# A change to a kernel

A Trainium2 kernel in raw Bass. Each change is traced through the code before it is run; then its result is given, and at the end why.

## The inputs

From the reference program:

~~~python
D_MODEL = 1024
BATCH = 1
SEQ = 512
DEPTH = 1
RET_HEADS = 8
RET_DK = 64
RET_DV = 128
RET_CHUNK = 128
DIFF_HEADS = 8
DIFF_DK = 64
DIFF_DV = 2 * DIFF_DK
Q_BLOCK = 128
EPS = 1e-6
RET_QK = RET_HEADS * RET_DK
RET_V = RET_HEADS * RET_DV
DIFF_QK = DIFF_HEADS * 2 * DIFF_DK
DIFF_V = DIFF_HEADS * DIFF_DV
IN_SPLITS = (RET_QK, RET_QK, RET_V, RET_V, DIFF_QK, DIFF_QK, DIFF_V, DIFF_V, D_MODEL, D_MODEL)
N_IN = 2 * RET_QK + 2 * RET_V + 2 * DIFF_QK + 2 * DIFF_V + 2 * D_MODEL
D_MIX = D_MODEL
A_HEAD_DIM = 64
A_HEADS = (D_MIX // 2) // A_HEAD_DIM
A_WIDTH = A_HEADS * A_HEAD_DIM
DILATED_PATTERNS = ((128, 1), (512, 4), (2048, 16))
BLOCK = 128
B_HEADS = 8
QK_NOPE_DIM = 64
QK_ROPE_DIM = 32
V_HEAD_DIM = (D_MIX - A_WIDTH) // B_HEADS
B_WIDTH = B_HEADS * V_HEAD_DIM
Q_LORA_RANK = 256
KV_LORA_RANK = 128
ROPE_THETA = 10000.0
REL_BUCKETS = 32
REL_MAX_DISTANCE = 2048
IN_COLS = sum(IN_SPLITS_2)
_drawn_inputs = setup_inputs
def setup_inputs(seed=0):
    out = dict(first_inputs(seed))
    for name, value in second_inputs(seed + 1).items():
        if name != "x":
            out[name + "_2"] = value
    return out
def setup_inputs(seed=0):
    import zlib
    import numpy as np
    out = dict(_drawn_inputs(seed))
    spreads = {}
    factors = {'norm_g': 3.206,
     'ret_norm_g': 8.0,
     'diff_q_norm_g': 8.0,
     'diff_k_norm_g': 8.0,
     'diff_lq1': 200.0,
     'diff_lk1': 53.648,
     'diff_lq2': 8.0,
     'diff_lk2': 8.0,
     'diff_sub_norm_g': 8.0,
     'rel_bias_2': 8.0,
     'norm_gain_2': 6.105,
     'a_q_gain_2': 8.0,
     'a_k_gain_2': 8.0,
     'q_c_gain_2': 8.0,
     'kv_c_gain_2': 8.0,
     'qn_gain_2': 8.0,
     'qr_gain_2': 8.0,
     'kn_gain_2': 8.0,
     'kr_gain_2': 8.0}
    for name, (base, spread) in spreads.items():
        noise = np.random.default_rng([zlib.crc32(name.encode()), seed]).standard_normal(out[name].shape)
        drawn = base * np.exp(spread * noise) if base else spread * noise
        out[name] = __import__('jax').numpy.asarray(drawn.astype(out[name].dtype))
    for name, factor in factors.items():
        out[name] = (out[name] * factor).astype(out[name].dtype)
    return out
~~~

## The kernel

This version passes the check below. Parts that the changes do not touch are left out, as marked.

~~~python
from contextlib import ExitStack
import numpy as np
import concourse.bass as bass
from concourse import mybir
F32 = mybir.dt.float32
F32R = mybir.dt.float32r
I32 = mybir.dt.int32
ALU = mybir.AluOpType
ACT = mybir.ActivationFunctionType
AX = mybir.AxisListType
P = 128
S = 512
D = 1024
TT = S // P
KD = D // P
EPS = 1e-6
MASKED = -1.0e30
RH, RDK, RDV = 8, 64, 128
H, DK, DV = 8, 64, 128
N_IN = 9216
A_W = 512
QL, KVL, ROPE, NOPE = 256, 128, 32, 64
# ... lines 23 to 52 left out
GROUPS = plan()
NG = len(GROUPS)
NK = [g[3] for g in GROUPS]
SLAB0 = [sum(NK[:i]) for i in range(NG)]
GROUP_OF = [g for g in range(NG) for _ in range(NK[g])]
CHUNKS = [(g, k, min(CHUNK, NK[g] - k)) for g in range(NG) for k in range(0, NK[g], CHUNK)]
CHUNK_OF = [c for c, (_, _, n) in enumerate(CHUNKS) for _ in range(n)]
CHUNK_START = [SLAB0[g] + k for g, k, _ in CHUNKS]
# ... lines 61 to 67 stand in the diff
          G_LAYER2: ("x", "h", 24)}
# ... lines 69 to 82 stand in the diff
    lg = np.log1p(-np.exp2(f(-5.0) - np.arange(RH, dtype=f))).astype(f)
    pos = np.arange(P, dtype=f)
    rel = pos[None, :] - pos[:, None]
# ... lines 86 to 97 left out
    count = sum(((dd % r == 0) & (dd // r <= w // r)).astype(int) for w, r in ((128, 1), (512, 4), (2048, 16)))
    valid = (d >= 0) & (count > 0)
    onehot = ((bucket[None] == np.arange(32)[:, None]) & valid[None]).astype(f)
    logc = np.where(valid, np.log(np.maximum(count, 1)), MASKED).astype(f)
# ... lines 102 to 110 left out
def build(nc, a):
    with ExitStack() as ctx:
        def sb(name, shape, dt, scope=ctx):
            return scope.enter_context(nc.sbuf_tensor(name, shape, dt))
# ... lines 115 to 128 left out
        o_sb = sb("o_sb", [P, TT, D], F32)
        with ExitStack() as scope:
            z_sb = sb("z_sb", [P, TT, 3072], F32, scope)
# ... lines 132 to 174 left out
        stat = sb("stat", [P, 64], F32)
        acc = sb("acc", [P, 20], F32)
        rs_a = sb("rs_a", [P, 64], F32)
        rs_b = sb("rs_b", [P, 64], F32)
        rstd = sb("rstd", [P, 64], F32)
# ... lines 180 to 183 left out
        rms = sb("rms", [P, 2, 2, TT], F32)
        k_rope = sb("k_rope", [P, TT, ROPE], F32)
        squares_d = prob[:, 0, :, :]
# ... lines 187 to 202 left out
        z_by_act, z_by_dve, th_ready, th_used = sem("z_by_act"), sem("z_by_dve"), sem("th_ready"), sem("th_used")
        t_ready, t_hi, t_lo = sem("t_ready"), sem("t_hi"), sem("t_lo")
        sq_ready, sq_used, src_ready = sem("sq_ready"), sem("sq_used"), sem("src_ready")
        acc_ready = sem("acc_ready")
        cols_ready, lam_dots, lam_exps, lam_ready = sem("cols_ready"), sem("lam_dots"), sem("lam_exps"), sem("lam_ready")
        row_mm, row_ready, o_normed = sem("row_mm"), sem("row_ready"), sem("o_normed")
# ... lines 209 to 217 left out
        gd_tanh, o_squared = sem("gd_tanh"), sem("o_squared")
        p_t, p_hi, p_lo, o_mm, o_out = sem("p_t"), sem("p_hi"), sem("p_lo"), sem("o_mm"), sem("o_out")
        trig_in, trig, latent = sem("trig_in"), sem("trig"), sem("latent")
        dve_chain, pool_chain = sem("dve_chain"), sem("pool_chain")
        act_evacs = [sum(4 for g in range(n) if BY_ACT[g]) for n in range(NG + 1)]
        dve_evacs = [sum(4 for g in range(n) if not BY_ACT[g]) for n in range(NG + 1)]
        def z_freed(eng, g, t):
            if BY_ACT[g]:
                eng.wait_ge(z_by_act, act_evacs[g] + t + 1)
            else:
                eng.wait_ge(z_by_dve, dve_evacs[g] + t + 1)
# ... lines 229 to 234 left out
        DIFF = dict(n0=0, u0=0, j0=0, heads=H, jobs=H, J=2, e=128)
# ... lines 236 to 299 left out
        def _(sp):
# ... lines 301 to 310 left out
            for half in range(2):
                for t in range(TT):
                    sp.dma_start(x_sb[:, t, 512 * half:512 * half + 512],
                                 a["x"][0, P * t:P * (t + 1), 512 * half:512 * half + 512]).then_inc(x_loaded[half], 16)
# ... lines 315 to 325 left out
            for c in range(2, len(CHUNKS)):
# ... lines 327 to 339 left out
                if g == G_ATT2 + 1 and k == 4:
                    for h in range(H):
                        if h >= 2:
                            sp.wait_ge(s_max, set_count(ATT2, 4 * (h - 1)))
                        else:
                            sp.wait_ge(sq_used, SQUARES)
# ... lines 346 to 349 left out
            for i in range(2):
                for t in range(TT):
                    sp.wait_ge(z_by_dve, dve_evacs[NG - 2 + i] + t + 1)
# ... lines 353 to 356 left out
        def _(act):
            count = {"t": 0, "th": 0, "acc": 0}
# ... lines 359 to 366 left out
            def take(g, t):
                _, _, width, _, kind, arg = GROUPS[g]
                if kind != "gateT":
                    act.wait_ge(z_ready, 4 * g + t + 1)
                if kind == "copy":
                    if g == G_RET_OUT + 2 and t == 0:
                        act.wait_ge(z_by_dve, dve_evacs[G_RET_OUT + 2])
                    if NORMED_INPUT[g]:
                        layer = int(g >= G_LAYER2)
                        act.wait_ge(rms_ready, layer + 1)
                        act.activation((z_ret if g < G_RET else z_sb)[:, t, arg:arg + width], Z[t][:, 0:width], ACT.Copy,
                                       scale=rms[:, layer, 0, t:t + 1]).then_inc(z_by_act, 1)
                    else:
                        act.copy(z_sb[:, t, arg:arg + width], Z[t][:, 0:width]).then_inc(z_by_act, 1)
                elif kind == "copykv":
                    act.copy(m_sb[:, t, arg:arg + width], Z[t][:, 0:width]).then_inc(z_by_act, 1)
                elif kind == "tanh":
                    act.activation(tanh_of(g)[:, t, arg:arg + width], Z[t][:, :], ACT.Tanh,
                                   scale=rms[:, 0, 1, t:t + 1]).then_inc(z_by_act, 1)
                elif kind == "gate_d":
                    if t >= 2:
                        act.wait_ge(z_by_dve, dve_evacs[g] + t - 1)
                    elif g == G_DIFF:
                        act.wait_ge(th_used, 8)
                    else:
                        act.wait_ge(z_by_dve, dve_evacs[G_DIFF] + t + 3)
                    act.activation(tmp[:, t % 2, :], Z[t][:, :], ACT.Tanh,
                                   scale=rms[:, 0, 1, t:t + 1]).then_inc(gd_tanh, 1)
                elif kind in ("gate", "gateT"):
                    if count["th"] >= 2:
                        act.wait_ge(th_used, count["th"] - 1)
                    if kind == "gateT":
                        act.wait_ge(z_by_dve, dve_evacs[g] + t + 1)
                        act.activation(tmp[:, t % 2, :], gateT[:, arg // P + t, :], ACT.Tanh,
                                       scale=0.5).then_inc(th_ready, 1)
                    else:
                        act.activation(tmp[:, t % 2, :], Z[t][:, :], ACT.Tanh,
                                       scale=rms[:, 0, 1, t:t + 1]).then_inc(th_ready, 1)
                    count["th"] += 1
            def turned(dst, gain):
                act.wait_ge(t_ready, count["t"] + 1)
                act.activation(dst, A[count["t"] % 4][:, :], ACT.Copy, scale=gain).then_inc(t_hi, 1)
                count["t"] += 1
            def row_squares(layer):
                for t in range(TT):
                    if layer:
                        act.wait_ge(z_by_dve, dve_evacs[G_LAYER2])
# ... lines 414 to 417 left out
            def retention(stage):
# ... lines 419 to 465 left out
                for p in range(1, pairs + 1) if stage == KD else ():
# ... lines 467 to 473 left out
                    for hh in range(2):
                        h = 2 * (p - 1) + hh
                        act.wait_ge(r_i, 2 * p)
                        act.copy(o_sb[:, :, RDV * h:RDV * (h + 1)],
# ... lines 478 to 482 left out
            def diff_queries(w):
                act.wait_ge(qk_t, 2 * w + 1)
                act.activation(qT_hi[:, w % 2, :], diff_qk_bank(w, 0)[:, :], ACT.Copy,
                               scale=gains(DIFF, w)[0]).then_inc(qk_hi, 1)
            def diff_keys(w):
                act.wait_ge(qk_t, 2 * w + 2)
                act.activation(kT_hi[:, w % 2, :], diff_qk_bank(w, 1)[:, :], ACT.Copy,
                               scale=gains(DIFF, w)[1]).then_inc(qk_hi, 1)
            def diff_values(h):
                if h >= 2:
                    act.wait_ge(o_mm, 4 * (h - 1))
                if h == H // 2:
                    act.wait_ge(z_by_act, act_evacs[G_DIFF0 + 3])
                act.copy(v_slot(v_hi, DIFF, h), v_cols(DIFF, h)).then_inc(v_hi_r, 1)
            def diff():
                N = 4 * H
                for n in range(N + 4):
                    h, i = divmod(n, 4)
# ... lines 501 to 513 left out
                    yield
                    if i in (1, 2) and h + 1 < H:
                        (diff_queries if i == 1 else diff_keys)(h + 1)
                        yield
                    if i == 2 and n >= 6:
                        hd = (n - 6) // 4
                        act.wait_ge(o_mm, 4 * hd + 4)
                        for t in range(TT):
                            c = 32 + H * t + hd
                            act.activation(prob[:, 1, 0, P * t:P * (t + 1)], A[3][:, DV * t:DV * (t + 1)], ACT.Square,
                                           accum_out=stat[:, c:c + 1]).then_inc(o_squared, 1)
                    if i == 1 and 1 <= h < H:
                        diff_values(h)
                    yield
# ... lines 528 to 562 left out
                        p = n // 8 - 1
                        act.wait_ge(head_gated, 2 * p + 2)
                        act.copy(hT_hi[:, p, :], tmp[:, p % 2, :]).then_inc(pair_hi, 1)
# ... lines 566 to 571 stand in the diff
                    for _ in range(diff_due(v + t) - diff_due(v + t - 1)):
                        next(steps)
                    if k == KD - 1:
                        take(g, t)
            act.wait_ge(cols_ready, 1)
            act.activation(cols[:, 35:36], cols_in[:, 35:36], ACT.Copy, scale=DK ** -0.5)
            steps = diff()
            for g in range(NG + 1):
                n = NK[g] if g < NG else 0
                for k in range(0 if g and in_diff(g - 1) else min(n, 2)):
# ... lines 582 to 584 left out
                if g and not in_diff(g - 1):
# ... lines 586 to 594 left out
                if in_diff(g):
                    for k in range(KD):
                        diff_slot(g, k, steps)
                    continue
                if g:
                    if g - 1 == G_LAT:
                        act.wait_ge(z_by_act, act_evacs[g])
                        for t in range(TT):
                            for i, (c0, c1) in enumerate(((0, 256), (256, 384), (384, 416))):
                                act.activation(tmp[:, 0, 0:c1 - c0], z_sb[:, t, Z_CQ + c0:Z_CQ + c1], ACT.Square,
                                               accum_out=acc[:, 8 + 4 * i + t:9 + 4 * i + t]).then_inc(acc_ready, 1)
                                count["acc"] += 1
                                act.wait_ge(acc_ready, 8 + count["acc"])
# ... lines 608 to 627 left out
                for k in range(3, n):
                    hi(SLAB0[g] + k)
                    if g == G_RET and k < KD - 1:
# ... lines 631 to 640 stand in the diff
                        turned(turn_dst[TURNED[g + 1][1]][0][:, k - 4, :], turn_gain(g + 1, k - 4))
                    if g in TURNED and k < 7:
                        turned(dst[:, k + 1, :], turn_gain(g, k + 1))
        @block.gpsimd
        def _(pool):
            chain = [0]
            def link(ins):
                ins.then_inc(pool_chain, 1)
                chain[0] += 1
                pool.wait_ge(pool_chain, chain[0])
            count = {"sq": 0}
# ... lines 652 to 658 left out
            def square(src, width, diff=False):
                q = count["sq"]
                if q >= 2:
                    pool.wait_ge(sq_used, q - 1)
                dst = (squares_d if diff else bias)[:, q % 2, 0:width]
                if len(src.shape) == 3:
                    dst = dst.rearrange("p (t e) -> p t e", t=src.shape[1])
                pool.tensor_tensor(dst, src, src, ALU.mult).then_inc(sq_ready, 1)
                count["sq"] += 1
            def retention(stage):
# ... lines 669 to 681 left out
                if stage == 0:
                    pool.wait_ge(z_by_act, 16)
# ... lines 684 to 697 left out
            def query_square(i):
                t, half = divmod(i, 2)
                square(z_sb[:, t, Z_QLAT + 384 * half:Z_QLAT + 384 * (half + 1)], 384)
            def latent_queries(step):
# ... lines 702 to 704 left out
                half = ROPE // 2
# ... lines 706 to 727 left out
            def diff_bias(h):
                if h >= 2:
                    pool.wait_ge(s_max, 8 * (h - 1))
                else:
                    pool.wait_ge(sq_used, RH + 2 * TT)
                pool.tensor_scalar(bias[:, h % 2, :], dist[:, :], 2.0 ** -h, 0.5, ALU.mult,
                                   ALU.mult).then_inc(bias_r, 1)
            def diff_values(h):
                pool.wait_ge(v_hi_r, h + 1)
                pool.tensor_tensor(v_slot(v_lo, DIFF, h), v_cols(DIFF, h), v_slot(v_hi, DIFF, h),
                                   ALU.subtract).then_inc(v_lo_r, 1)
            def diff():
                N = 4 * H
                for n in range(N + 4):
# ... lines 742 to 747 left out
                    yield
                    if i in (1, 2) and h + 1 < H:
                        yield
                    if i == 2 and h + 1 < H:
                        diff_bias(h + 1)
                    if i == 1 and 1 <= h < H:
                        diff_values(h)
                    yield
# ... lines 756 to 778 left out
                        pool.tensor_tensor(hT_lo[:, p, :], tmp[:, p % 2, :], hT_hi[:, p, :],
                                           ALU.subtract).then_inc(pair_lo, 1)
# ... lines 781 to 792 stand in the diff
                for k in range(0 if g and in_diff(g - 1) else min(n, 3)):
                    lo(SLAB0[g] + k)
# ... lines 795 to 800 left out
                if in_diff(g):
                    for k in range(KD):
                        diff_slot(g, k, steps)
                    continue
                if g and g - 1 == G_ATT2:
                    attention()
                for k in range(3, n):
# ... lines 808 to 816 stand in the diff
                        if g - 1 == 25 and k == 3:
                            pool.wait_ge(latent, 2)
                        c0, t = HEAD_NORM[g - 1], k - 3
                        pool.wait_ge(z_by_act, act_evacs[g - 1] + t + 1)
                        square(z_sb[:, t, c0:c0 + 512], 512)
                    if g - 1 == G_KHEADS and k < 7:
                        t = k - 3
                        pool.wait_ge(z_by_act, act_evacs[g])
                        square(m_sb[:, t, :].rearrange("p (h e) -> p h e", h=H)[:, :, 0:NOPE], 512)
# ... lines 826 to 830 left out
        def _(dve):
            chain = [0]
            def link(ins):
                ins.then_inc(dve_chain, 1)
# ... lines 835 to 841 stand in the diff
                        link(dve.tensor_scalar(w.bitcast(I32), v.bitcast(I32), 1, None, ALU.logical_shift_right))
                        link(dve.tensor_scalar(y.bitcast(I32), w.bitcast(I32), -1.0, RSQRT_MAGIC, ALU.mult, ALU.add))
                    else:
                        link(dve.tensor_tensor(w, y, y, ALU.mult))
                        link(dve.scalar_tensor_tensor(w, w, -0.5, v, ALU.mult, ALU.mult))
                        link(dve.scalar_tensor_tensor(y, w, 1.5, y, ALU.add, ALU.mult))
            def query_norms(part):
                if part == 0:
                    dve.wait_ge(sq_used, count["sq"])
# ... lines 851 to 857 stand in the diff
                dve.scalar_tensor_tensor(dst_lo, A[count["t"] % 4][:, :], gain, dst_hi,
                                         ALU.mult, ALU.subtract).then_inc(t_lo, 1)
                count["t"] += 1
            def row_rms(layer):
                dve.wait_ge(acc_ready, TT * (layer + 1))
                link(dve.tensor_scalar(rs_a[:, 0:TT], acc[:, TT * layer:TT * (layer + 1)], 1.0 / D, EPS,
                                       ALU.mult, ALU.add))
                rsqrt(TT)
                link(dve.tensor_copy(rms[:, layer, 0, :], rstd[:, 0:TT]))
                dve.tensor_scalar(rms[:, layer, 1, :], rstd[:, 0:TT], 0.5, None, ALU.mult).then_inc(rms_ready, 1)
            def sum_squares(out, view):
                dve.wait_ge(sq_ready, count["sq"] + 1)
                dve.tensor_reduce(out, view, AX.X, ALU.add).then_inc(sq_used, 1)
                count["sq"] += 1
            def head_sums(t, buf):
                sum_squares(stat[:, 8 * t:8 * t + 8], buf[:, count["sq"] % 2, :].rearrange("p (h e) -> p h e", h=8))
# ... lines 874 to 888 stand in the diff
                    return
                zt = Z[t][:, :]
                if kind == "gate_d":
                    dve.wait_ge(gd_tanh, arg // 512 * TT + t + 1)
                    if g == G_DIFF and t == 0:
                        dve.wait_ge(t_lo, TURN0[G_RET_OUT] + KD)
                    dve.scalar_tensor_tensor(o_sb[:, t, arg:arg + 512], tmp[:, t % 2, :], 1.0, zt, ALU.add,
                                             ALU.mult).then_inc(z_by_dve, 1)
                    return
                if kind == "gate":
                    count["th"] += 1
                    dve.wait_ge(th_ready, count["th"])
                    if t == 0:
                        dve.wait_ge(o_normed, 4)
                    th = tmp[:, t % 2, :]
                    dve.scalar_tensor_tensor(th, th, 1.0, zt, ALU.add, ALU.mult).then_inc(z_by_dve, 1)
                    dve.wait_ge(z_by_dve, dve_evacs[g] + t + 1)
                    o = o_sb[:, t, arg:arg + 512]
                    dve.scalar_tensor_tensor(o, o, rms[:, 0, 0, t:t + 1], th, ALU.mult, ALU.mult).then_inc(th_used, 1)
                    return
                dve.wait_ge(z_ready, 4 * g + t + 1)
                if kind == "mix":
                    dve.scalar_tensor_tensor(m_sb[:, t, arg:arg + 512], sg_sb[:, t, arg:arg + 512], 1.0, zt,
                                             ALU.add, ALU.mult).then_inc(z_by_dve, 1)
                elif kind == "mixadd":
                    dve.scalar_tensor_tensor(tmp[:, t % 2, :], tanh_of(g)[:, t, arg:arg + 512], 1.0, zt,
                                             ALU.add, ALU.mult).then_inc(z_by_dve, 1)
                    dve.wait_ge(z_by_dve, dve_evacs[g] + t + 1)
                    m = m_sb[:, t, arg:arg + 512]
                    dve.tensor_tensor(m, m, tmp[:, t % 2, :], ALU.add).then_inc(gated, 1)
                elif kind == "residual":
# ... lines 920 to 922 left out
                    dve.tensor_tensor(xx, xx, zt, ALU.add).then_inc(z_by_dve, 1)
            def take_gates(g):
                k0 = GROUPS[g][5] // P
                for t in range(TT + 1):
                    if t < TT:
# ... lines 928 to 930 left out
                        dve.tensor_tensor(gateT[:, k0 + t, :], Z[t][:, :], rms_row[:, :], ALU.mult).then_inc(z_by_dve, 1)
                    if t:
                        count["th"] += 1
                        dve.wait_ge(th_ready, count["th"])
# ... lines 935 to 952 stand in the diff
                    dve.tensor_tensor(o, o, r, ALU.mult).then_inc(o_normed, 1)
            def retention(start):
# ... lines 955 to 969 left out
                def states(p):
# ... lines 971 to 973 left out
                    for c in range(3):
                        src = (A[3], A[3], A[2])[c]
                        for hh in range(2):
                            rows = slice(RDK * hh, RDK * (hh + 1))
                            add = src[rows, 256 * (c % 2) + P * hh:256 * (c % 2) + P * (hh + 1)]
                            if c == 0:
                                last = dve.tensor_copy(st_f[rows, 0, :], add)
                            else:
                                last = dve.scalar_tensor_tensor(st_f[rows, c, :], st_f[rows, c - 1, :],
                                                                chunk_c[rows, p:p + 1], add, ALU.mult, ALU.add)
# ... lines 984 to 989 left out
                def head_sums(p):
                    for hh in range(2):
                        sum_squares(stat[:, 0:32].rearrange("p (t h) -> p t h", t=TT)[:, :, 2 * p + hh],
                                    bias[:, hh, :].rearrange("p (t e) -> p t e", t=TT))
# ... lines 994 to 999 left out
                for p in range(pairs + 1):
# ... lines 1001 to 1025 left out
                    if p:
                        for hh in range(2):
# ... lines 1028 to 1030 left out
                            o = o_sb[:, 1:TT, RDV * h:RDV * (h + 1)]
                            dve.scalar_tensor_tensor(o, Z[2 + hh][:, P:S].rearrange("p (t e) -> p t e", t=3),
                                                     qdec_c[:, h:h + 1], o, ALU.mult, ALU.add).then_inc(r_o, 1)
# ... lines 1034 to 1037 left out
                    if p > 1:
                        head_sums(p - 2)
                head_sums(pairs - 1)
                scale_heads()
            def diff_queries(w):
                dve.wait_ge(qk_hi, 2 * w + 1)
                dve.scalar_tensor_tensor(qT_lo[:, w % 2, :], diff_qk_bank(w, 0)[:, :], gains(DIFF, w)[0],
                                         qT_hi[:, w % 2, :], ALU.mult, ALU.subtract).then_inc(qk_lo, 1)
            def diff_keys(w):
                dve.wait_ge(qk_hi, 2 * w + 2)
                dve.scalar_tensor_tensor(kT_lo[:, w % 2, :], diff_qk_bank(w, 1)[:, :], gains(DIFF, w)[1],
                                         kT_hi[:, w % 2, :], ALU.mult, ALU.subtract).then_inc(qk_lo, 1)
            def diff():
                N = 4 * H
                for n in range(N + 4):
# ... lines 1053 to 1056 left out
                    if n < N:
# ... lines 1058 to 1062 left out
                        for j in range(2):
                            dve.wait_ge(s_mm, 2 * n + j + 1)
                            dve.tensor_tensor_reduce(prob_at(DIFF, j, n, w), A[j][:, 0:w], bias[:, h % 2, S - w:S], -1.0,
                                                     TOP, ALU.add, ALU.min, nmax[:, j, n:n + 1]).then_inc(s_max, 1)
# ... lines 1067 to 1069 left out
                        dve.wait_ge(p_hi, m + 1)
                        dve.tensor_tensor(pT_lo[:, m % 2, 0:wm], A[2][:, 0:wm], pT_hi[:, m % 2, 0:wm],
                                          ALU.subtract).then_inc(p_lo, 1)
                    if i == 3 and n >= 7:
                        hd = h - 1
                        dve.wait_ge(o_squared, TT * (hd + 1))
                        o = o_sb[:, :, DV * hd:DV * (hd + 1)]
                        dve.tensor_tensor(o, A[3][:, :].rearrange("p (t e) -> p t e", t=TT), o,
                                          ALU.mult).then_inc(o_out, 1)
                    if 1 <= n < N + 1:
                        m = n - 1
                        wm = P * (m % 4 + 1)
                        dve.wait_ge(s_scaled, m + 1)
                        p0 = prob_at(DIFF, 0, m, wm)
                        dve.scalar_tensor_tensor(p0, p0, rinv[:, m, 0:1], prob_at(DIFF, 1, m, wm), ALU.mult,
                                                 ALU.add).then_inc(s_comb, 1)
                    yield
                    if i in (1, 2) and h + 1 < H:
# ... lines 1088 to 1107 stand in the diff
                ph, e, N = ATT2, 64, 8 * H
                def qk(w):
                    job, K = ph["j0"] + w, rows_of(ph, w)
# ... lines 1111 to 1114 left out
                def scores(n):
# ... lines 1116 to 1126 left out
                    dve.tensor_tensor_reduce(prob_at(ph, 0, n, w), score_bank(ph, n, 0)[:, 0:w], b, -1.0, TOP,
                                             ALU.add, ALU.min, nmax[:, 0, n % 32:n % 32 + 1]).then_inc(s_max, 1)
                if start:
                    qk(0)
                    return
                for n in range(N + 8):
# ... lines 1133 to 1139 stand in the diff
                        m = (n - 1) % 32
                        dve.reciprocal(rinv[:, m, 0:1], rsum[:, m, 0:1]).then_inc(s_inv, 1)
                    if n < N and i == 2 and starts_job(ph, h + 1):
# ... lines 1143 to 1149 left out
                    if n >= 8 and i == 0:
                        hd = h - 2
                        p = hd // 2
                        dve.wait_ge(o_mm, ph["n0"] + 4 * hd + 4)
                        if p >= 2:
                            dve.wait_ge(pair_lo, p - 1)
                        rows = slice(e * (hd % 2), e * (hd % 2 + 1))
                        dve.tensor_tensor(tmp[rows, p % 2, :], out_bank(hd)[0:e, :], gateT[rows, p, :],
                                          ALU.mult).then_inc(head_gated, 1)
            def rotate(view, heads, cos, sin, scr):
                half = ROPE // 2
                t1, t2 = view[:, :, :, 0:half], view[:, :, :, half:ROPE]
                n = TT * heads * half
                a1, a2 = (scr[:, i, 0:n].rearrange("p (t h f) -> p t h f", t=TT, h=heads) for i in range(2))
                c = cos.unsqueeze(2).broadcast_to([P, TT, heads, half])
                s_ = sin.unsqueeze(2).broadcast_to([P, TT, heads, half])
# ... lines 1166 to 1170 left out
                link(dve.tensor_tensor(t2, t2, a1, ALU.add))
            ang = bias[:, 1, 0:64]
            def latent_start():
                pos_f, turns = rs_a[:, 0:TT], bias[:, 1, 256:320]
# ... lines 1175 to 1177 left out
                link(dve.tensor_scalar(turns, ang, 0.15915494309189535, ROUND_MAGIC, ALU.mult, ALU.add))
                link(dve.tensor_scalar(turns, turns, -ROUND_MAGIC, None, ALU.add))
                for part in TWO_PI_PARTS:
                    link(dve.scalar_tensor_tensor(ang, turns, -part, ang, ALU.mult, ALU.add))
                link(dve.tensor_scalar(ang, ang, -3.1415925, 3.1415925, ALU.max, ALU.min))
                link(dve.scalar_tensor_tensor(bias[:, 1, 64:128], ang, -1.0, ang, ALU.mult, ALU.min))
                dve.tensor_scalar(bias[:, 1, 64:128], bias[:, 1, 64:128], 1.5707963267948966, None,
                                  ALU.add).then_inc(trig_in, 1)
                dve.wait_ge(acc_ready, 8 + 12)
                for i, width in enumerate((QL, KVL, ROPE)):
                    link(dve.tensor_scalar(rs_a[:, 4 * i:4 * i + 4], acc[:, 8 + 4 * i:12 + 4 * i], 1.0 / width, EPS,
                                           ALU.mult, ALU.add))
                rsqrt(12)
                for t in range(TT):
                    for i, (c0, c1) in enumerate(((0, 256), (256, 384))):
                        zz = z_sb[:, t, Z_CQ + c0:Z_CQ + c1]
                        dve.tensor_scalar(zz, zz, rstd[:, 4 * i + t:4 * i + t + 1], None, ALU.mult).then_inc(src_ready, 1)
                    dve.scalar_tensor_tensor(k_rope[:, t, :], z_sb[:, t, Z_CQ + 384:Z_CQ + 416],
                                             rstd[:, 8 + t:9 + t], rope_g[:, 1, :], ALU.mult,
                                             ALU.mult).then_inc(latent, 1) if t == 3 else \
                        link(dve.scalar_tensor_tensor(k_rope[:, t, :], z_sb[:, t, Z_CQ + 384:Z_CQ + 416],
                                                      rstd[:, 8 + t:9 + t], rope_g[:, 1, :], ALU.mult, ALU.mult))
# ... lines 1200 to 1204 left out
                rotate(k_rope[:, :, :].unsqueeze(2), 1, cos_k, sin_k, tmp)
            k4 = z_sb[:, :, Z_KCAT:Z_KCAT + 768].rearrange("p t (h e) -> p t h e", h=H)
            kv4 = m_sb[:, :, :].rearrange("p t (h e) -> p t h e", h=H)
            def latent_key_sums():
                for t in range(TT):
                    sum_squares(rsum[:, 8 * t:8 * t + 8, 0], bias[:, count["sq"] % 2, :].rearrange("p (h e) -> p h e", h=8))
            def latent_norms():
                def query_sums(i):
                    view = bias[:, count["sq"] % 2, 0:384].rearrange("p (h e) -> p h e", h=4)
                    dve.wait_ge(sq_ready, count["sq"] + 1)
                    dve.tensor_reduce(stat[:, 4 * i:4 * i + 4], view[:, :, 0:NOPE], AX.X, ALU.add)
                    sum_squares(stat[:, 32 + 4 * i:36 + 4 * i], view[:, :, NOPE:MLA_K])
                dve.wait_ge(sq_used, count["sq"])
                query_sums(0)
                link(dve.tensor_scalar(rs_a[:, 0:32], rsum[:, 0:32, 0], 1.0 / NOPE, EPS, ALU.mult, ALU.add))
                rsqrt(32)
                query_sums(1)
                for t in range(TT):
                    dve.tensor_tensor(k4[:, t, :, 0:NOPE], kv4[:, t, :, 0:NOPE],
                                      rstd[:, 8 * t:8 * t + 8].unsqueeze(2).broadcast_to([P, H, NOPE]), ALU.mult)
                    link(dve.tensor_copy(k4[:, t, :, NOPE:MLA_K],
                                         k_rope[:, t, :].unsqueeze(1).broadcast_to([P, H, ROPE])))
# ... lines 1227 to 1232 left out
            link(dve.tensor_scalar(cols[:, 16:24], cols_in[:, 16:24], 1.0 - LAM_INIT, 0.5, ALU.mult, ALU.mult))
            link(dve.tensor_scalar(cols[:, 37:38], cols_in[:, 37:38], DK ** -0.5, None, ALU.mult))
# ... lines 1235 to 1244 stand in the diff
                    for k in range(4 if g in EARLY else 0, KD):
                        turned(d_lo[:, k, :], d_hi[:, k, :], turn_gain(g, k))
                        if k == 3 and g in (0, G_LAYER2):
                            row_rms(int(g > 0))
                if g + 1 in EARLY:
# ... lines 1250 to 1258 stand in the diff
                    take_gates(g)
                else:
                    for t in range(TT):
                        take(g, t)
                if g == G_ROW:
                    dve.wait_ge(d_loaded, 16 * 8)
                    for i in range(2):
                        link(dve.tensor_tensor_reduce(rs_b[:, 0:DK], lam_v[:, 2 * i, :], lam_v[:, 2 * i + 1, :], 1.0, 0.0,
                                                      ALU.mult, ALU.add, lam[:, i:i + 1]))
                    dve.engine_nop().then_inc(lam_dots, 1)
                    for part in (*ret_queries(0), *ret_queries(1)):
                        for hh in range(2):
                            rows = slice(RDK * (1 - hh), RDK * (2 - hh))
                            last = dve.tensor_scalar(part[rows, hh, :].rearrange("p (a b) -> p a b", a=TT),
                                                     ident[rows, :].unsqueeze(1).broadcast_to([RDK, TT, P]), 0.0, 1.0,
# ... lines 1274 to 1276 left out
                    link(dve.tensor_tensor(bias_row[:, 0:512], A[0][0:H, :], logc[:, 0:512], ALU.add))
                    dve.tensor_tensor(bias_row[:, 512:640], A[1][0:H, 0:128], logc[:, 512:640],
                                      ALU.add).then_inc(row_ready, 1)
                if g == G_RET0:
                    retention(start=True)
                if g == G_RET:
                    dve.wait_ge(lam_exps, 1)
                    link(dve.tensor_tensor(lam[:, 1:2], lam[:, 3:4], lam[:, 2:3], ALU.subtract))
                    dve.tensor_scalar(lam[:, 0:1], lam[:, 1:2], -LAM_INIT, None, ALU.add).then_inc(lam_ready, 1)
# ... lines 1286 to 1298 left out
                if g in HEAD_NORM:
                    head_norm(HEAD_NORM[g])
        @block.tensor
        def _(pe):
            count = {"t": 0}
            def mm3(out, l_hi, l_lo, r_hi, r_lo, first, last):
                pe.matmul(out, l_hi, r_hi, start=first, stop=False)
                pe.matmul(out, l_hi, r_lo, start=False, stop=False)
                return pe.matmul(out, l_lo, r_hi, start=False, stop=last)
            def turn(src, k):
                q = count["t"]
# ... lines 1310 to 1315 left out
            def retention(stage):
# ... lines 1317 to 1352 left out
                if stage == 1:
                    pe.wait_ge(z_by_act, 8)
# ... lines 1355 to 1367 left out
                for p in range(1, pairs + 1) if stage == KD else ():
# ... lines 1369 to 1373 left out
                    pe.wait_ge(z_by_act, act_evacs[G_RET + 1])
# ... lines 1375 to 1400 left out
            def diff_turn(w, i):
                c0 = q_cols(DIFF, w)[i]
# ... lines 1403 to 1409 left out
            def diff():
# ... lines 1411 to 1424 left out
                def outputs(m):
# ... lines 1426 to 1428 left out
                    if im == 0 and hm:
                        pe.wait_ge(o_out, hm)
# ... lines 1431 to 1521 left out
            def turn_when_ready(g, k):
                half = k // 4
                if k % 4 == 0:
                    if g == 0:
                        pe.wait_ge(x_loaded[half], 16 * TT)
# ... lines 1527 to 1533 stand in the diff
                        pe.wait_ge(z_by_dve, dve_evacs[G_OUT] + 4 * (half + 1))
                turn(turn_src[TURNED[g][0]], k)
            def project(g):
                _, _, width, nk, kind, _ = GROUPS[g]
                if G_RET_OUT <= g < G_RET_OUT + 2 or G_DIFF_OUT <= g < G_DIFF_OUT + 2:
                    a_hi, a_lo, k0 = oT_hi, oT_lo, 0
                elif G_UQ <= g < G_UKV + 2:
# ... lines 1541 to 1545 left out
                for k in range(nk):
                    s = SLAB0[g] + k
                    if g in TURNED:
# ... lines 1549 to 1555 stand in the diff
                    if k == START_SLAB and g == G_ATT2:
                        pe.wait_ge(head_normed, 24)
                        attention(start=True)
# ... lines 1559 to 1566 left out
                    for t in range(TT):
# ... lines 1568 to 1580 left out
                        if in_diff(g):
                            v = TT * (KD * (g - G_DIFF0) + k) + t
                            for _ in range(diff_due(v) - diff_due(v - 1)):
                                next(steps)
# ... lines 1585 to 1587 left out
            steps = diff()
            for g in range(NG):
# ... lines 1590 to 1599 left out
                if g == G_CT:
                    pe.wait_ge(src_ready, 8)
                    for k in range(3):
                        turn(z_sb[:, :, Z_CQ:Z_CQ + 384], k)
# ... lines 1604 to 1609 left out
                if g == G_ATT2:
                    pe.wait_ge(z_by_dve, dve_evacs[G_OUT2])
# ... lines 1612 to 1642 left out
~~~

## The check

Each version is built for the chip and then run in the instruction-level simulator with its race detector on. The run must end, and the outputs must be finite and agree with the reference within bounds. A version can fail by a data race, a semaphore race, a deadlock, NaN or inf, wrong values, a read of memory that it has not written, or a refusal by the build. The simulator fills memory that was never written with NaN and refuses most reads of bytes that still belong to an earlier tile. The race detector takes semaphore waits and drains, with what follows from them, as order. Queue order serves between TensorE's matmuls and transposes, except in the row-tile case below; on another engine it does not order a compute instruction's write after an earlier compute instruction's read, whatever the distance. It also counts as data races, when nothing orders them, two engines on one PSUM bank and 32-partition quadrant, reads included; two matmuls from different row tiles of one tiling mode into one bank and quadrant; and two Pool instructions in which different Q7 cores both read or both write the same 16 partitions, the cores being counted from each operand's start partition. A wait on an engine's compute instruction covers its earlier compute instructions. Most reads of SBUF or PSUM bytes last written under another tensor's name are refused, padding included.

## Change 1, to the kernel above

~~~diff
--- before.py
+++ after.py
@@ -61,7 +61,7 @@
 BY_ACT = [g[4] in ("copy", "copykv", "tanh") for g in GROUPS]
 G_RET_OUT, G_DIFF_OUT, G_OUT, G_LAYER2, G_UQ, G_UKV, G_OUT2 = 8, 20, 22, 24, 28, 30, 34
 G_ROW, G_LAM, G_RET0, G_RET, G_LAT, G_CT, G_KHEADS, G_QHEADS, G_ATT2 = 1, 2, 3, 4, 24, 26, 31, 32, 33
-G_QD, G_DIFF, G_DIFF0, G_DIFF1 = 10, 13, 14, 19
+G_QD, G_DIFF, G_DIFF0, G_DIFF1 = 10, 13, 13, 19
 START_SLAB = 5
 HEAD_NORM = {10: 0, 11: 1024, 14: 512, 15: 1536, 25: 0, 26: 512}
 TURNED = {0: ("x", "h", 0), G_RET_OUT: ("o", "o", 8), G_DIFF_OUT: ("o", "o", 16), G_OUT: ("m", "h", 41),
@@ -69,14 +69,19 @@
 TURN0 = {g: KD * i for i, g in enumerate(TURNED)}
 EARLY = (G_RET_OUT, G_DIFF_OUT, G_OUT)
 SQUARES = RH + TT * (len(HEAD_NORM) + 3)
+DIFF_FIRST, DIFF_SECOND, DIFF_THIRD, DIFF_LAST = 10, 116, 160, 208
 def diff_due(v):
-    if v < 84:
-        return 36 * (v + 1) // 84
-    if v < 130:
-        return 36 + 22 * (v - 83) // 46
-    return min(86, 58 + 28 * (v - 129) // 34)
+    if v < DIFF_FIRST:
+        return 0
+    if v < DIFF_SECOND:
+        return 36 * (v - DIFF_FIRST + 1) // (DIFF_SECOND - DIFF_FIRST)
+    if v < DIFF_THIRD:
+        return 36 + 22 * (v - DIFF_SECOND + 1) // (DIFF_THIRD - DIFF_SECOND)
+    return min(86, 58 + 28 * (v - DIFF_THIRD + 1) // (DIFF_LAST - DIFF_THIRD))
 def in_diff(g):
     return G_DIFF0 <= g <= G_DIFF1
+def normed_in(g):
+    return in_diff(g) and g - 1 in HEAD_NORM and g - 1 > G_DIFF
 NORMED_INPUT = [g[0] in ("w_in", "w_in_2") for g in GROUPS]
 def shape_constants():
     f = np.float32
@@ -566,6 +571,10 @@
             def diff_slot(g, k, steps):
                 s, v = SLAB0[g] + k, TT * (KD * (g - G_DIFF0) + k)
                 hi(s + 3)
+                if g == G_DIFF0 and k == 1:
+                    diff_queries(0)
+                    diff_keys(0)
+                    diff_values(0)
                 if g + 1 in EARLY and k >= 4:
                     turned(turn_dst[TURNED[g + 1][1]][0][:, k - 4, :], turn_gain(g + 1, k - 4))
                 for t in range(TT):
@@ -631,10 +640,6 @@
                         retention(k)
                     if g == G_RET0 and k in (5, 7):
                         retention(k // 2 - 1)
-                    if k == START_SLAB and g == G_DIFF:
-                        diff_queries(0)
-                        diff_keys(0)
-                        diff_values(0)
                     if k == START_SLAB and g == G_ATT2:
                         attention(start=True)
                     if g + 1 in EARLY and k >= 4:
@@ -781,12 +786,16 @@
             def diff_slot(g, k, steps):
                 v = TT * (KD * (g - G_DIFF0) + k)
                 lo(SLAB0[g] + k + 3)
-                if g - 1 in HEAD_NORM and 1 <= k <= TT:
-                    c0, t = HEAD_NORM[g - 1], k - 1
-                    pool.wait_ge(z_by_act, act_evacs[g - 1] + t + 1)
-                    square(z_sb[:, t, c0:c0 + 512], 512, diff=True)
-                for _ in range(diff_due(v + 3) - diff_due(v - 1)):
-                    next(steps)
+                if g == G_DIFF0 and k == 1:
+                    diff_bias(0)
+                    diff_values(0)
+                for half in range(2):
+                    if normed_in(g) and k < 2:
+                        c0, t = HEAD_NORM[g - 1], 2 * k + half
+                        pool.wait_ge(z_by_act, act_evacs[g - 1] + t + 1)
+                        square(z_sb[:, t, c0:c0 + 512], 512, diff=True)
+                    for _ in range(diff_due(v + 2 * half + 1) - diff_due(v + 2 * half - 1)):
+                        next(steps)
             steps = diff()
             for g in range(NG + 1):
                 n = NK[g] if g < NG else 0
@@ -808,9 +817,6 @@
                     lo(SLAB0[g] + k)
                     if g == G_RET and k < KD - 1:
                         retention(k)
-                    if k == START_SLAB + 1 and g == G_DIFF:
-                        diff_bias(0)
-                        diff_values(0)
                     if k == START_SLAB + 1 and g == G_ATT2:
                         attention(start=True)
                     if g and g - 1 in HEAD_NORM and k < 7:
@@ -835,7 +841,7 @@
                 chain[0] += 1
                 dve.wait_ge(dve_chain, chain[0])
             count = {"t": 0, "sq": 0, "th": 0}
-            def rsqrt(n, parts=range(5)):
+            def rsqrt(n, parts=range(4)):
                 v, y, w = rs_a[:, 0:n], rstd[:, 0:n], rs_b[:, 0:n]
                 for part in parts:
                     if part == 0:
@@ -851,7 +857,7 @@
                     link(dve.tensor_scalar(rs_a[:, 0:32], stat[:, 0:32], 1.0 / NOPE, EPS, ALU.mult, ALU.add))
                     link(dve.tensor_scalar(rs_a[:, 32:64], stat[:, 32:64], 1.0 / ROPE, EPS, ALU.mult, ALU.add))
                 rsqrt(64, (part,))
-                if part == 4:
+                if part == 3:
                     dve.engine_nop().then_inc(latent, 1)
             def turned(dst_lo, dst_hi, gain):
                 dve.wait_ge(t_hi, count["t"] + 1)
@@ -874,15 +880,21 @@
             def head_scale(c0):
                 dve.wait_ge(sq_used, count["sq"])
                 link(dve.tensor_scalar(rs_a[:, 0:32], stat[:, 0:32], 1.0 / DK, EPS, ALU.mult, ALU.add))
-                rsqrt(32)
+                for part in range(4):
+                    rsqrt(32, (part,))
+                    if part < 3:
+                        yield
                 for t in range(TT):
+                    yield
                     zz = z_sb[:, t, c0:c0 + 512].rearrange("p (h e) -> p h e", h=8)
                     dve.tensor_tensor(zz, zz, rstd[:, 8 * t:8 * t + 8].unsqueeze(2).broadcast_to([P, 8, DK]),
                                       ALU.mult).then_inc(head_normed, 1)
+                yield
             def head_norm(c0):
                 for t in range(TT):
                     head_sums(t, bias)
-                head_scale(c0)
+                for _ in head_scale(c0):
+                    pass
             def take(g, t):
                 _, _, width, _, kind, arg = GROUPS[g]
                 if BY_ACT[g]:
@@ -935,18 +947,29 @@
                         gt = gateT[:, k0 + t - 1, :]
                         dve.scalar_tensor_tensor(gt, tmp[:, (t - 1) % 2, :], 1.0, gt, ALU.add,
                                                  ALU.mult).then_inc(th_used, 1)
-            def scale_heads(diff=False):
-                if diff:
-                    dve.wait_ge(o_squared, TT * H)
-                    dve.wait_ge(o_out, H)
-                else:
-                    dve.wait_ge(sq_used, count["sq"])
-                sums = stat[:, 32:64] if diff else stat[:, 0:32]
-                link(dve.tensor_scalar(rs_a[:, 0:32], sums, 1.0 / DV, EPS, ALU.mult, ALU.add))
+            def diff_heads_normed(half):
+                n = H // 2 * (half + 1)
+                dve.wait_ge(o_squared, TT * n)
+                dve.wait_ge(o_out, n)
+                sums = stat[:, 32:64].rearrange("p (t h) -> p t h", t=TT)[:, :, n - H // 2:n]
+                link(dve.tensor_scalar(rs_a[:, 0:16].rearrange("p (t h) -> p t h", t=TT), sums, 1.0 / DV, EPS,
+                                       ALU.mult, ALU.add))
+                for part in range(4):
+                    rsqrt(16, (part,))
+                    if part < 3:
+                        yield
+                r4 = rstd[:, 0:16].rearrange("p (t h) -> p t h", t=TT)
+                link(dve.tensor_tensor(r4, r4, rms[:, 0, 0, :].unsqueeze(2).broadcast_to([P, TT, H // 2]), ALU.mult))
+                for t in range(TT):
+                    yield
+                    o = o_sb[:, t, 512 * half:512 * half + 512].rearrange("p (h e) -> p h e", h=H // 2)
+                    r = rstd[:, 4 * t:4 * t + 4].unsqueeze(2).broadcast_to([P, H // 2, DV])
+                    dve.tensor_tensor(o, o, r, ALU.mult).then_inc(o_normed, 1)
+                yield
+            def scale_heads():
+                dve.wait_ge(sq_used, count["sq"])
+                link(dve.tensor_scalar(rs_a[:, 0:32], stat[:, 0:32], 1.0 / DV, EPS, ALU.mult, ALU.add))
                 rsqrt(32)
-                if diff:
-                    r4 = rstd[:, 0:32].rearrange("p (t h) -> p t h", t=TT)
-                    link(dve.tensor_tensor(r4, r4, rms[:, 0, 0, :].unsqueeze(2).broadcast_to([P, TT, H]), ALU.mult))
                 for t in range(TT):
                     o = o_sb[:, t, :].rearrange("p (h e) -> p h e", h=H)
                     r = rstd[:, H * t:H * (t + 1)].unsqueeze(2).broadcast_to([P, H, DV])
@@ -1088,20 +1111,25 @@
                         (diff_queries if i == 1 else diff_keys)(h + 1)
                         yield
                     yield
-            def diff_slot(g, k, steps):
+            def diff_slot(g, k, steps, norms):
                 v = TT * (KD * (g - G_DIFF0) + k)
-                if g - 1 in HEAD_NORM and 1 <= k <= TT:
-                    head_sums(k - 1, squares_d)
-                if g - 1 in HEAD_NORM and k == TT + 1:
-                    head_scale(HEAD_NORM[g - 1])
+                if g == G_DIFF0 and k == 1:
+                    diff_queries(0)
+                    diff_keys(0)
                 for t in range(TT):
+                    if normed_in(g) and 2 <= TT * k + t <= 8 and t % 2 == 0:
+                        head_sums(2 * k + t // 2 - 1, squares_d)
                     for _ in range(diff_due(v + t) - diff_due(v + t - 1)):
                         next(steps)
+                    if normed_in(g) and k in (3, 4):
+                        next(norms[g])
+                    if g == G_DIFF0 + 4 and k in (5, 6):
+                        next(norms["first"])
+                    if g == G_DIFF1 and k in (5, 6):
+                        next(norms["second"])
                     if k == KD - 1:
                         take(g, t)
                 if g + 1 in EARLY and k >= 4:
-                    if k == 4:
-                        scale_heads(diff=True)
                     d_hi, d_lo = turn_dst[TURNED[g + 1][1]]
                     turned(d_lo[:, k - 4, :], d_hi[:, k - 4, :], turn_gain(g + 1, k - 4))
             def attention(start=False):
@@ -1133,7 +1161,7 @@
                     h, i = divmod(n, 4)
                     if n < N:
                         scores(n)
-                    if 1 <= n <= 5:
+                    if 1 <= n <= 4:
                         query_norms(n - 1)
                     if 1 <= n < N + 1:
                         dve.wait_ge(s_exp, set_count(ph, n - 1) + 1)
@@ -1235,10 +1263,12 @@
             link(dve.tensor_scalar(cols[:, 39:40], cols_in[:, 39:40], MLA_K ** -0.5, None, ALU.mult))
             dve.engine_nop().then_inc(cols_ready, 1)
             steps = diff()
+            norms = {G_DIFF0 + 2: head_scale(HEAD_NORM[G_DIFF0 + 1]), G_DIFF0 + 3: head_scale(HEAD_NORM[G_DIFF0 + 2]),
+                     "first": diff_heads_normed(0), "second": diff_heads_normed(1)}
             for g in range(NG):
                 if in_diff(g):
                     for k in range(KD):
-                        diff_slot(g, k, steps)
+                        diff_slot(g, k, steps, norms)
                     continue
                 if g in TURNED:
                     d_hi, d_lo = turn_dst[TURNED[g][1]]
@@ -1250,9 +1280,6 @@
                     d_hi, d_lo = turn_dst[TURNED[g + 1][1]]
                     for k in range(4):
                         turned(d_lo[:, k, :], d_hi[:, k, :], turn_gain(g + 1, k))
-                if g == G_DIFF:
-                    diff_queries(0)
-                    diff_keys(0)
                 if g == G_ATT2:
                     attention(start=True)
                 if GROUPS[g][4] == "gateT":
@@ -1527,7 +1554,7 @@
                     elif g == G_RET_OUT:
                         pe.wait_ge(th_used, 4 * (half + 1))
                     elif g == G_DIFF_OUT:
-                        pe.wait_ge(o_normed, 8)
+                        pe.wait_ge(o_normed, 4 * (half + 2))
                     elif g == G_OUT:
                         pe.wait_ge(gated, 4 * (half + 1))
                     else:
@@ -1549,7 +1576,7 @@
                         pe.wait_ge(t_lo, TURN0[g] + k + 1)
                     if g == G_ATT2 + 1:
                         pe.wait_ge(pair_lo, k + 1)
-                    if k == START_SLAB and g == G_DIFF:
+                    if k == 1 and g == G_DIFF0:
                         pe.wait_ge(head_normed, 8)
                         diff_turn(0, 0)
                         diff_turn(0, 1)
~~~

### Trace

1. The diff in order.
 - `G_DIFF0` 14 → 13: group 13 joins the interleaved range, so `v` runs 0..223 over 7 groups.
 - `diff_due`: new pacing constants 10, 116, 160, 208; `normed_in` is added.
 - ACT `diff_slot`: `diff_queries(0)`, `diff_keys(0)`, `diff_values(0)` move to k=1 of group 13; the old place at k=5 goes.
 - Pool: `diff_bias(0)` and `diff_values(0)` move likewise. Squares go to half slots of k<2, into `squares_d`.
 - `rsqrt` has 4 parts; `query_norms` ends at part 3 and increments `latent` there.
 - `head_scale` becomes a generator. `diff_heads_normed(half)` replaces `scale_heads(diff=True)`; it touches `rs_a`, `rstd`, `stat[:,32:64]`, `o_sb` and `o_normed`.
 - DVE `diff_slot` drives these generators.
 - PE: the `o_normed` wait becomes `4 * (half + 2)`; the first turn moves to k=1 of group 13.

2. Number of steps. `diff()` on DVE has 36 trips of two yields, plus one more for i in (1,2) with h<7: 72 + 14 = 86. `diff_due(207)` = 58 + 28*48//48 = 86, and later v stay at 86. No generator is exhausted. One head takes 10 yields: 2, 3, 3, 2.

3. Generators. `head_scale` yields 3 + 4 + 1 = 8 times; k in (3,4) with four t calls it 8 times. `diff_heads_normed` also yields 8 times and is called 8 times at k in (5,6). The last multiply is issued in the eighth call. The counts agree.

4. Head sums. `2 <= TT*k+t <= 8`, t even, gives 2, 4, 6, 8, and `2*k + t//2 - 1` gives 0, 1, 2, 3. Pool squares 0..3 come at (k,half) = (0,0), (0,1), (1,0), (1,1). Buffers alternate by the same count, guarded by `sq_ready` and `sq_used`.

5. Can the turn for head 4 deadlock? `diff_queries(4)` is call 34. 36*(v-9)//106 reaches 34 at v=110, group 16 k=3 t=2, while the scale for group 15 ends at v=115. The PE wait inside `diff_turn` is left out. The old pacing put call 34 at v=79 and the group-15 scale at v=84, the same order, so that wait cannot need the key norms. Keys are call 37, at v=117, past 115. This closes.

6. `rsqrt` with 4 parts is the magic start plus three Newton steps: relative error about 3e-2, 2e-3, 5e-6, then fp32 rounding. Values hold.

7. Output scaling. `first` starts at group 17 k=5, v=148, where `diff_due` is 36 + 22*33//44 = 52. Head 3's `o_out` is at n=19, call 49, already issued. `second` starts at v=212, after call 86. `o_normed` goes 4, 8, 12. PE waits 8 for half 0 and 12 for half 1; half 0 turns only heads 0..3. No cycle with the DVE `turned` at k=4.

8. ACT `diff_values(4)` waits `act_evacs[G_DIFF0 + 3]`, now `act_evacs[16]`, which no longer covers group 16. Does it read the second V half unordered? It is call 45, v=133. Call 44 on ACT waits `qk_t` for `diff_turn(5, 0)`. PE reaches call 44 at v=131, after its group-17 k=0 matmuls for t=0..3. Those reuse `Z[t]` and need `z_freed(16, t)`; the placement of that call is in omitted lines, but bank reuse needs it. The lost wait is replaced by that chain. For head 0 the chain is the same, through the k=1 turn of group 13.

9. Now the gate, which lives in `o_sb`. `take(17, t)`, kind `gate_d`, writes
`dve.scalar_tensor_tensor(o_sb[:, t, arg:arg + 512], ...).then_inc(z_by_dve, 1)`.
The table is omitted, but 14 and 15 are normed q and k, the old `act_evacs[17]` wait puts V at 16, and heads 4..7 need their gate before 18 is taken, so the second gate is 17, columns 512:1024. Writes are issued at k=7, v=156..159.

10. The reader is `dve.tensor_tensor(o, A[3]..., o, ALU.mult)` at i==3, n>=7, with hd=h-1. For hd=4, n=23: calls before it are 50 + 2 + 3 + 3 = 58, so it is in call 59. `diff_due(160)` = 58 + 28//48 = 58; `diff_due(161)` = 58 + 56//48 = 59. The read is issued at v=161, group 18 k=0 t=1, over all four t.

11. What orders the four gate writes before that read? No DVE wait on `z_by_dve` stands between. The order can only come back through another engine. PE waits `z_freed(17, t)` before group 18's first matmul into `Z[t]`. PE's call 59 follows its t=1 matmul, so what it signals there carries z_by_dve only up to `dve_evacs[17] + 2`: t=0 and t=1. The t=2 and t=3 frees are waited on by PE afterwards.

12. Other chains are tried. `o_squared` >= 20 comes from ACT call 58, fed by `o_mm`, issued by PE no later. ACT's take of group 17 waits `dve_evacs[g] + t - 1`, covering at t=3 two evacuations. The visible `p_hi` wait concerns an earlier score (its index line is omitted), and rests on `s_comb` work from before the gates and on PE's call 59, which covers t=0 and t=1 only. `s_max` for n=23 is incremented after the gates, but nothing DVE waits for before `o_out` in the printed code requires it. Omitted lines 1053 to 1062 carry score-side waits that cannot be checked.

13. Old pacing for comparison: call 59 came at 58 + 28*2//34 = 59, v=131, group 18 k=0 t=3. There PE had waited on all four frees before its call 59, so the chain covered every gate write. The new pacing starts its third segment at v=160 and moves the read two matmul slots earlier.

14. Does DVE queue order serve? The Trainium skill's VectorE page says the drain does not make a same-engine read-after-write safe and that a semaphore is the way. One intervening op removed staleness in its measurements, so values may well be right, but the detector counts only waits and drains.

15. Weighing. Counts, norms, turns and `rsqrt` close. The open place is the read of `o_sb[:, 2:4, 512:640]` in call 59, after gate writes whose completion no printed wait covers. It is independent of timing. A data race is the forecast; an omitted wait could still save it.

Verdict before the run: it fails with a data race (chance of passing: 27 in 100).

### Result

The version failed with a data race.

~~~text
RaceCondition: Single-core race (core 0)
READ(o_sb) without proper synchronization with prior op WRITE(o_sb) which is DVE instruction #448, but this READ is only synchronized with DVE instructions through #447.
Prior Instruction I-4230 : DVE TensorScalarPtr wait:S[gd_tanh]>=7 out=[dt.float32@o_sb_set+2560:[[4096, 128], [1, 512]]] in=[dt.float32@tmp_set:[[1024, 128], [1, 512]], 1, dt.float32@Z2_set:[[512, 128], [1, 512]]] op0=AluOpType.add reverse0=False op1=AluOpType.mult reverse1=False apply_transpose=False is_tensor_scalar_addr=False is_scalar_tensor_tensor=True is_tensor_tensor_scan=False negate_second_output=False  update:S[z_by_dve]++1
Current Instruction I-4243 : DVE TensorTensor wait:S[o_squared]>=20 out=[dt.float32@o_sb_set+512:[[4096, 128], [1024, 4], [1, 128]]] in=[dt.float32@A3_set:[[512, 128], [1, 512]], dt.float32@o_sb_set+512:[[4096, 128], [1024, 4], [1, 128]]] op=AluOpType.mult  update:S[o_out]++1
~~~

## Why change 1 failed

Another version passed the same check. Against the failing version:

~~~diff
--- before.py
+++ after.py
@@ -497,7 +497,7 @@
                 if h >= 2:
                     act.wait_ge(o_mm, 4 * (h - 1))
                 if h == H // 2:
-                    act.wait_ge(z_by_act, act_evacs[G_DIFF0 + 3])
+                    act.wait_ge(z_by_act, act_evacs[G_DIFF0 + 4])
                 act.copy(v_slot(v_hi, DIFF, h), v_cols(DIFF, h)).then_inc(v_hi_r, 1)
             def diff():
                 N = 4 * H
@@ -1096,6 +1096,8 @@
                     if i == 3 and n >= 7:
                         hd = h - 1
                         dve.wait_ge(o_squared, TT * (hd + 1))
+                        if hd % (H // 2) == 0:
+                            dve.wait_ge(z_by_dve, dve_evacs[(G_DIFF0 + 4 if hd else G_DIFF0) + 1])
                         o = o_sb[:, :, DV * hd:DV * (hd + 1)]
                         dve.tensor_tensor(o, A[3][:, :].rearrange("p (t e) -> p t e", t=TT), o,
                                           ALU.mult).then_inc(o_out, 1)
@@ -1559,6 +1561,8 @@
                         pe.wait_ge(gated, 4 * (half + 1))
                     else:
                         pe.wait_ge(z_by_dve, dve_evacs[G_OUT] + 4 * (half + 1))
+                if g == G_DIFF_OUT and k == 3:
+                    pe.wait_ge(o_out, H)
                 turn(turn_src[TURNED[g][0]], k)
             def project(g):
                 _, _, width, nk, kind, _ = GROUPS[g]
~~~

The fault lies in `o_sb`. The write is the second `gate_d` at t=2: offset 2560 = 2*1024 + 512, and `gd_tanh` >= 7 is 4 + 2 + 1. The read is the head-4 multiply, `S[o_squared]>=20`, over all four t. No printed DVE wait on `z_by_dve` lies between them, so order must return through PE, which waits for each `Z[t]` to be freed before group 18 reuses it (that call is left out; likely).

The new `diff_due` gives 58 at v=160 and 59 at v=161. Call 59 therefore falls at group 18, k=0, t=1, when PE has covered only the gates of t=0 and t=1. The message agrees: the read is synchronized through #447, and the t=2 write is #448. The old pacing put call 59 at t=3, after all four frees.

The repair's `dve.wait_ge(z_by_dve, dve_evacs[(G_DIFF0 + 4 if hd else G_DIFF0) + 1])` covers every gate through group 17, which is a real cure.

The check's rule decides: only waits and drains order DVE instructions. The Trainium skill's VectorE page says one intervening DVE op removed the staleness in its measurements. Several ops stand here (the t=3 gate, two score reductions), so a chip is likely unharmed (not run).

On a chip. Only the checker objects to this; by the code and the pages no harm to the result on a chip follows (not run).

The trace in hindsight. The forecast was right. Steps 9 to 11 decided it: call 59 at v=161, with t=2 and t=3 uncovered, just what the message prints; step 13 recounts the old v=131 correctly. 

Step 7 missed something. The weaker `pe.wait_ge(o_normed, 4 * (half + 2))` no longer implies head 7's `o_out`, yet the k=3 turn into `A[3]` follows it while DVE may still read `A[3]`. This is likely a second race; the passing version adds `pe.wait_ge(o_out, H)` at k == 3.

Steps 8, 11 and 12 rest on left-out waits. The result settles step 12's doubt about the score-side lines.

To carry over. When interleaving is re-paced, recount for each moved DVE read which slots of the other engine's bank-free waits precede it, since those may be its only order after an earlier DVE write. When a wait is lowered, list every bank it had also protected.
